# A change to a kernel

A Trainium2 kernel in raw Bass. Each change is traced through the code before it is run; then its result is given, and at the end why.

## The inputs

From the reference program:

~~~python
D_MODEL = 1024
BATCH = 1
SEQ = 1024
DEPTH = 2
EPS = 1e-6
D_ATT = D_MODEL // 2
D_HY = D_MODEL - D_ATT
ATT_HEADS = 4
ATT_V_DIM = D_ATT // ATT_HEADS
ATT_QK_DIM = ATT_V_DIM // 2
ROPE_DIM = ATT_QK_DIM // 4
ROPE_THETA = 500000.0
Q_BLOCK = 128
HY_SHORT_CONV = 3
HY_EMB_BANDS = 16
HY_EMB_DIM = 1 + 2 * HY_EMB_BANDS
HY_FILTER_FF = 64
HY_TARGET = 1e-2
HY_FAST_DECAY = 0.3
HY_SLOW_DECAY = 1.5
HY_MIN_DECAY = math.log(HY_TARGET) / HY_SLOW_DECAY
HY_MAX_DECAY = math.log(HY_TARGET) / HY_FAST_DECAY
IN_EVEN = 3 * D_ATT + 3 * D_HY
ML_HEADS = 4
ML_V_DIM = D_MODEL // ML_HEADS
ML_QK_DIM = ML_V_DIM // 2
ML_CHUNK = 128
SHORT_CONV = 3
ML_QK_W = 2 * ML_HEADS * ML_QK_DIM
IN_ODD = ML_QK_W + 2 * D_MODEL + 4 * ML_HEADS
N_GROUPS = 4
EXPERTS_PER_GROUP = 8
N_EXPERTS = N_GROUPS * EXPERTS_PER_GROUP
TOP_K = 2
D_EXPERT = D_MODEL // 2
MOE_BLOCK = 128
N_EVEN = (DEPTH + 1) // 2
N_ODD = DEPTH // 2
kernel_name = 'hybrid_diffattn_hyena_mlstm_hmoe_encoder'
~~~

The reference program's inputs, by name, type and shape:

~~~text
x: float32 [1, 1024, 1024]
mix_norm: float32 [2, 1024]
ffn_norm: float32 [2, 1024]
ev_w_in: float32 [1, 1024, 3072]
ev_q_norm: float32 [1, 64]
ev_k_norm: float32 [1, 64]
ev_lam_q1: float32 [1, 64]
ev_lam_k1: float32 [1, 64]
ev_lam_q2: float32 [1, 64]
ev_lam_k2: float32 [1, 64]
ev_subln: float32 [1, 128]
ev_hy_conv_w: float32 [1, 3, 1536]
ev_hy_conv_b: float32 [1, 1536]
ev_hy_f_w1: float32 [1, 33, 64]
ev_hy_f_b1: float32 [1, 64]
ev_hy_f_freq: float32 [1, 64]
ev_hy_f_w2: float32 [1, 64, 64]
ev_hy_f_b2: float32 [1, 64]
ev_hy_f_w3: float32 [1, 64, 1024]
ev_hy_skip: float32 [1, 512]
ev_w_out: float32 [1, 1024, 1024]
od_w_in: float32 [1, 1024, 3088]
od_conv_w: float32 [1, 3, 1024]
od_conv_b: float32 [1, 1024]
od_gate_b: float32 [1, 16]
od_out_norm: float32 [1, 1024]
od_w_out: float32 [1, 1024, 1024]
moe_wg: float32 [2, 1024, 4]
moe_bg: float32 [2, 4]
moe_we: float32 [2, 1024, 32]
moe_be: float32 [2, 32]
moe_w1: float32 [2, 32, 1024, 512]
moe_w3: float32 [2, 32, 1024, 512]
moe_w2: float32 [2, 32, 512, 1024]
~~~

## The kernel

This version passes the check below. Parts that the changes do not touch are left out, as marked.

~~~python
from contextlib import ExitStack
import numpy as np
import concourse.bass as bass
from concourse import mybir
F32 = mybir.dt.float32
F32R = mybir.dt.float32r
I32 = mybir.dt.int32
ALU = mybir.AluOpType
ACT = mybir.ActivationFunctionType
AX = mybir.AxisListType.X
P = 128
D = 1024
T = 1024
NT = T // P
KD = D // P
HALF = 512
EPS = 1e-6
AH = 4
DK = 64
# ... lines 20 to 22 left out
HC = 512 // P
FF = 64
EMB = 33
NF = 4
MH = 4
MV = 256
MVA = MV + 1
GROWS = 36
NEG = -1e30
KSCALE = 128 ** -0.5
NG = 4
EG = 8
NE = NG * EG
# ... lines 36 to 38 left out
NBLKP = 48
EMPTY = 2048
RING = 3
S_ATT, S_HY, S_OUT0, S_MOE0 = 0, 3, 6, 8
# ... lines 43 to 52 left out
def build(nc, I, out):
    ctx = ExitStack()
    with ctx:
# ... lines 56 to 68 left out
        def take(n):
            assert n <= POOL, n
            return pool[:n]
# ... lines 72 to 79 left out
        def sb(stack, name, shape, dt=F32, side=None):
            return stack.enter_context(nc.sbuf_tensor(name, shape, dt, side=side))
# ... lines 82 to 84 left out
        def sb_pair(stack, name, shape):
            at = -(-nc.sbuf_base // 32) * 32
            t = sb(stack, name, shape)
            return t, nc.alloc_sbuf_tensor_at(name + "_rest", shape, F32R, offset=at)
        ring, ring_rest = sb_pair(ctx, "ring", [P, RING, 4096])
# ... lines 90 to 95 left out
        xnT, xnL = sb_pair(ctx, "xnT", [P, KD, T])
        psum = ctx.enter_context(nc.psum_tensor("psum", [P, 8, 512], F32))
# ... lines 98 to 124 left out
        def load_chunk(sp, n):
            src = chunk_src(n)
            sp.dma_start(chunk_dst(n % RING, src), src).then_inc(chunk_in[n % RING], 16)
            issued[n % RING] = n // RING + 1
        def refill(sp, first, last, done, each):
            for n in range(first, last):
                if n + RING < S_END:
                    sp.wait_ge(done, each * (n - first + 1))
                    load_chunk(sp, n + RING)
# ... lines 134 to 139 left out
        def rest_of(out, whole, high):
            return nc.vector.tensor_tensor(out, whole, high.bitcast(F32), ALU.subtract)
        def split_product(dst, lhs, rhs, start, stop):
            nc.tensor.matmul(dst, lhs[0], rhs[0], start=start, stop=False)
            nc.tensor.matmul(dst, lhs[0], rhs[1], start=False, stop=False)
            return nc.tensor.matmul(dst, lhs[1], rhs[0], start=False, stop=stop)
        @phase
        def first_norm(src, gain):
            (gain_in, squared, mean_ok, root_ok, recip_ok, xn_ok, tr_lo, tr_hi, copied_lo, copied_hi) = take(10)
            x_in = pool[10:10 + NT // 2]
            with ExitStack() as st:
# ... lines 151 to 157 left out
                rows = src.rearrange("(j p) d -> p j d", p=P)
# ... lines 159 to 394 left out
        def attention(q, kH, kL, v, o):
            (scored, max_neg, expd, comb, turned_lo, turned_hi, wt_lo, wt_hi, summed, o_copied, lam_in, lam_ok,
             chain, q_high, q_rest) = take(15)
            with ExitStack() as st:
# ... lines 399 to 411 left out
                def pair(u):
                    b = 2 * (u % 3)
                    return psum[:, b:b + 2, :].rearrange("p a b -> p (a b)")
                with nc.Block() as block:
# ... lines 416 to 420 left out
                    def _(pe):
                        def scores(i, half):
# ... lines 423 to 429 left out
                            for n, (qs, ks) in enumerate(products):
                                for c in range(2):
                                    rows = slice(c * DK, (c + 1) * DK)
# ... lines 433 to 558 left out
        def out_route(name, yT, hs, head_gain, s0, xsrc, xdst, layer, slots, slot_gate, ctrl, xg):
# ... lines 560 to 565 left out
            with ExitStack() as st:
# ... lines 567 to 590 left out
                at = [0]
# ... lines 592 to 607 left out
                se = t("se", [P, 2, NT, EG])
# ... lines 609 to 613 left out
                both = t("both", [P, NT + 1, NE], F32R)
# ... lines 615 to 629 left out
                whole = plain[:].rearrange("p c k n -> p (c k n)")[:, 16 * (P + 3 * NBLKP):]
# ... lines 631 to 638 left out
                rows = xsrc.rearrange("(j p) d -> p j d", p=P)
                dst = xdst.rearrange("(j p) d -> p j d", p=P)
# ... lines 641 to 656 left out
                with nc.Block() as block:
# ... lines 658 to 735 left out
                    def _(pe):
                        def turn_y(j, half):
# ... lines 738 to 744 left out
                            for k in range(4):
                                at = (4 * half + k) * P
# ... lines 747 to 771 left out
                        def logits(j):
# ... lines 773 to 776 left out
                            at = j * (NG + NE)
# ... lines 778 to 811 left out
                    def _(act):
# ... lines 813 to 825 left out
                        def h_squares(j):
# ... lines 827 to 830 left out
                            for h in range(MH):
                                ins = nc.scalar.activation(h_sq[:, head(h)], hs[:, j, head(h)], ACT.Square,
# ... lines 833 to 839 left out
                        def move(j):
# ... lines 841 to 843 left out
                            nc.scalar.copy(xt[:, j % 2, 0:4, :], bank4(XT)).then_inc(copied_lo, 1)
# ... lines 845 to 869 left out
                        nc.scalar.copy(upperR[:], upper[:]).then_inc(ready, 1)
                        nc.scalar.copy(onesR[:], ones[:]).then_inc(ready, 1)
                        for j in range(NT):
# ... lines 873 to 879 left out
                            act.wait_ge(added, 2 * j + 2)
# ... lines 881 to 893 left out
                    def _(dve):
                        V = nc.vector
                        did = Tally(chain)
                        def step(ins):
                            dve.wait_ge(chain, did(ins))
# ... lines 899 to 915 left out
                        def h_scale(j):
# ... lines 917 to 922 left out
                            for h in range(MH):
                                ins = V.scalar_tensor_tensor(out=hs[:, j, head(h)], in0=hs[:, j, head(h)],
                                                             scalar=h_rs[:, j, h:h + 1], in1=h_bc[:, head(h)],
                                                             op0=ALU.mult, op1=ALU.mult)
                            ins.then_inc(h_scaled, 1)
# ... lines 928 to 932 left out
                        def add(j, c):
                            dve.wait_ge(proj, 2 * j + c + 1)
                            if c == 0:
                                dve.wait_ge(x_in[j % 3], 16 * (j // 3 + 1))
                            V.tensor_tensor(xr[:, j % 3, cols(c)], xr[:, j % 3, cols(c)], psum[:, 2 * (j % 2) + c, :],
                                            ALU.add).then_inc(added, 1)
# ... lines 939 to 1019 left out
                        V.tensor_tensor(ex[:, :, NG:NG + 1], mm[:, 1, :].unsqueeze(2), mm[:, 0, :].unsqueeze(2),
                                        ALU.subtract).then_inc(shifted, 1)
# ... lines 1022 to 1085 left out
        def hyena_project(z, yT, xnH, o, gain, post, hidden, consts):
# ... lines 1087 to 1089 left out
            with ExitStack() as st:
# ... lines 1091 to 1094 left out
                acc = sb(st, "conv_acc", [P, 2, T])
# ... lines 1096 to 1103 left out
                STEPS = 3 * HC
# ... lines 1105 to 1110 left out
                def piece(u):
                    return slice((u % 2) * 512, (u % 2 + 1) * 512)
                def head(h):
                    return slice(h * DV, (h + 1) * DV)
                def block_of(w, i):
                    c, ct = divmod(i, HC)
                    return w(S_HY + c)[:, :, ct * P:(ct + 1) * P]
                def x_piece(n):
                    half, quad = divmod(n, 2)
                    return (slice(None), slice(4 * quad, 4 * quad + 4), slice(half * 512, (half + 1) * 512))
                with nc.Block() as block:
                    @block.sync
                    def _(sp):
                        sp.dma_start(g_bc[:], gain.partition_broadcast(P)).then_inc(gain_in, 16)
                        sp.dma_start(cw[:], I["hy_conv_w"]).then_inc(weights_in, 16)
                        sp.dma_start(cb[:], I["hy_conv_b"]).then_inc(weights_in, 16)
                        for t, src in ((zp, I["c_positions"]), (w1, I["hy_w1"]), (w2, I["hy_w2"]), (fb, I["hy_fb"]),
# ... lines 1128 to 1134 stand in the diff
                            pe.wait_ge(scaled, j + 1)
                            if j >= 2:
                                pe.wait_ge(copied, j - 1)
                            for k in range(AH):
                                last = nc.tensor.transpose(psum[:, TURN + j % 2, k * P:(k + 1) * P],
                                                           o[:, j, k * P:(k + 1) * P], ident[:])
                            last.then_inc(turned, 1)
                        def hidden_layer(u):
                            if u == 0:
                                pe.wait_ge(mlp_in, 16 * 7)
                            if u < 2:
                                pe.wait_ge(copied, NT - 1 + u)
# ... lines 1147 to 1152 left out
                        for i in range(STEPS):
# ... lines 1154 to 1156 left out
                            for half in range(2):
                                ts = slice(half * 512, (half + 1) * 512)
                                for k in range(KD):
                                    if i == 0 and k % 4 == 0:
                                        pe.wait_ge(x_rest, 2 * half + k // 4 + 1)
# ... lines 1162 to 1164 left out
                            last.then_inc(proj, 1)
# ... lines 1166 to 1170 left out
                    def _(act):
# ... lines 1172 to 1174 left out
                        def squares(j):
                            if j >= 2:
                                act.wait_ge(squared, j - 1)
                            for h in range(AH):
                                ins = nc.scalar.activation(sq[:, j % 2, head(h)], o[:, j, head(h)], ACT.Square,
                                                           accum_out=ss[:, j, h:h + 1])
                            ins.then_inc(squared, 1)
# ... lines 1182 to 1184 left out
                        def move(j):
                            act.wait_ge(turned, j + 1)
                            nc.scalar.copy(yT[:, 0:4, j * P:(j + 1) * P],
                                           psum[:, TURN + j % 2, :].rearrange("p (k t) -> p k t", k=4)
                                           ).then_inc(copied, 1)
                        def split_w(i):
                            if i < STEPS:
                                if i % HC == 0:
                                    chunk_wait(act, S_HY + i // HC)
                                if i >= 2:
                                    act.wait_ge(proj, i - 1)
                                nc.scalar.copy(wH[:, i % 2, :, :], block_of(wide, i)).then_inc(w_high, 1)
                        split_w(0)
                        for n in range(4):
                            nc.scalar.copy(xnH[x_piece(n)], xnT[x_piece(n)]).then_inc(x_high, 1)
# ... lines 1200 to 1203 left out
                        for i in range(STEPS):
                            act.wait_ge(proj, i + 1)
# ... lines 1206 to 1217 left out
                            if i == MLP - 2:
                                act.wait_ge(squared, NT)
                                act.dma_start(w3b, I["hy_w3"][1]).then_inc(back_in, 16)
# ... lines 1221 to 1223 left out
                    def _(dve):
# ... lines 1225 to 1239 left out
                        def both_directions():
                            dve.wait_ge(mlp_in, 16 * 7)
                            dve.wait_ge(back_in, 16)
                            for s, op in ((0, ALU.add), (1, ALU.subtract)):
                                rows = slice(s * FF, (s + 1) * FF)
                                nc.vector.tensor_tensor(w3[rows, :], w3[rows, :], w3b[rows, :], op).then_inc(summed, 1)
# ... lines 1246 to 1249 left out
                        def scale(j):
                            dve.wait_ge(root_ok, j + 1)
                            dve.wait_ge(chain, did(nc.vector.reciprocal(rs[:, j, :], sd[:, j, :])))
                            for h in range(AH):
                                ins = nc.vector.scalar_tensor_tensor(out=o[:, j, head(h)], in0=o[:, j, head(h)],
                                                                     scalar=rs[:, j, h:h + 1], in1=g_bc[:, head(h)],
                                                                     op0=ALU.mult, op1=ALU.mult)
                            ins.then_inc(scaled, 1)
# ... lines 1258 to 1263 left out
                        for n in range(4):
                            dve.wait_ge(x_high, n + 1)
                            rest_of(xnL[x_piece(n)], xnT[x_piece(n)], xnH[x_piece(n)]).then_inc(x_rest, 1)
# ... lines 1267 to 1275 left out
                        for i in range(STEPS):
# ... lines 1277 to 1289 left out
                            dst = (z[:, ct, :], a, yT[:, 4 + ct, :])[c]
# ... lines 1291 to 1306 left out
        def hyena_filter(z, zT, hidden, consts, hs, hd, hinv):
# ... lines 1308 to 1311 left out
            with ExitStack() as st:
# ... lines 1313 to 1318 left out
                with nc.Block() as block:
                    @block.tensor
                    def _(pe):
                        def filters(n):
                            par, mt = divmod(n, NF)
                            t0 = par + 2 * mt * P
                            if n >= 2:
                                pe.wait_ge(mixed, 2 * n - 2)
                            for s in range(2):
                                rows = slice(s * FF, (s + 1) * FF)
# ... lines 1329 to 1331 left out
                        def turn(n):
                            par, mt = divmod(n, NF)
# ... lines 1334 to 1352 left out
                    def _(act):
                        def decay(n):
                            if n >= 2:
                                act.wait_ge(mixed, 2 * n - 2)
# ... lines 1357 to 1359 left out
                        for n in range(NT):
                            if n + 1 < NT:
                                decay(n + 1)
                            act.wait_ge(mixed, 2 * n + 2)
# ... lines 1364 to 1367 left out
                            if n == 0:
                                act.wait_ge(sized, 1)
                                nc.scalar.activation(total[0:1, :], hs[0:1, 0, :], ACT.Abs).then_inc(patched, 1)
                            if n % 2 == 0:
                                act.wait_ge(turned, n + 1)
                                nc.scalar.copy(zT[:, n, :], psum[:, 4, :]).then_inc(moved[0], 1)
# ... lines 1374 to 1382 left out
                    def _(dve):
# ... lines 1384 to 1389 left out
                        for n in range(NT):
# ... lines 1391 to 1393 left out
                            nc.vector.tensor_tensor(hs[:, n, :], psum[:, 2 * b, :], dec[:, b, :], ALU.mult
                                                    ).then_inc(mixed, 1)
                            nc.vector.tensor_tensor(hd[:, n, :], psum[:, 2 * b + 1, :], dec[:, b, :], ALU.mult
                                                    ).then_inc(mixed, 1)
                            if n:
                                larger(n - 1)
                            if n % 2:
                                dve.wait_ge(turned, n + 1)
                                nc.vector.tensor_copy(zT[:, n, :], psum[:, 5, :]).then_inc(moved[1], 1)
                        larger(NT - 1)
                        dve.wait_ge(normed, 1)
                        nc.vector.tensor_scalar(row[:], psum[0:1, SUM, :], EPS, None, ALU.add).then_inc(row_ok, 1)
                        dve.wait_ge(normed, 2)
# ... lines 1407 to 1424 stand in the diff
                def order_of(n, what):
                    return 2 * n + what + (n >= 3)
                MID = 6
                RESULTS = 2 * PIECES + 1
                SUMMED = PIECES - 3
                with nc.Block() as block:
                    @block.sync
                    def _(sp):
                        def load_inverse(kt):
                            sp.dma_start(inverse_table(kt), I["c_idft"][:, :, kt, :].rearrange("s p m -> p s m")
                                         ).then_inc(inv_in[kt], 16)
                        for n in range(PIECES):
# ... lines 1437 to 1443 stand in the diff
                        sp.wait_ge(done, order_of(SUMMED, 1) + 1)
                        for kt in range(2):
                            load_inverse(kt)
# ... lines 1447 to 1468 stand in the diff
                                                    inverse_table(kt)[:, s, :], start=(kt == 0 and s < 2),
                                                    stop=(kt == NF - 1 and s >= 2))
                        pe.wait_ge(copied, RESULTS)
                        for kt in range(NF):
                            pe.wait_ge(mixed, kt + 1)
                            pe.wait_ge(inv_in[kt], 16)
                            if kt < NF - 1:
                                for s in range(4):
                                    for ct in range(HC):
                                        inverse((s % 2) * HC + ct, s, kt)
                            else:
                                for i in range(2 * HC):
                                    inverse(i, i // HC, kt)
                                    inverse(i, 2 + i // HC, kt).then_inc(back, 1)
                    @block.scalar
                    def _(act):
# ... lines 1485 to 1490 stand in the diff
                            if t == 0 and kt:
                                act.wait_ge(mixed, kt)
                            keep(order_of(n, 1), K[:, t, :])
                            if n == 2:
                                keep(MID, mid, slice(0, 1))
                                act.wait_ge(skip_in, 16)
                            if 3 <= n < 3 + HC:
                                nc.scalar.activation(z[:, n - 3, :], z[:, n - 3, :], ACT.Copy, scale=skip[:, n - 3:n - 2]
                                                     ).then_inc(skipped, 1)
# ... lines 1500 to 1505 stand in the diff
                            [(0, 2, 1), (1, 3, 1), (2, 0, 1), (3, 1, 1)],
                            [(0, 3, 1), (1, 2, 1), (2, 1, 1), (3, 0, 1)],
                        ]
                        for kt in range(NF):
                            dve.wait_ge(copied, order_of(4 * kt + 3, 1) + 1)
                            if kt:
                                dve.wait_ge(mixed, kt)
# ... lines 1513 to 1546 stand in the diff
                            y = acc[:, i % 2, :]
                            dve.wait_ge(back, i + 1)
                            nc.vector.scalar_tensor_tensor(out=y, in0=psum[:, i, :],
                                                           scalar=hinv[:, ct:ct + 1], in1=z[:, ct, par:T:2],
                                                           op0=ALU.mult, op1=ALU.add).then_inc(added, 1)
                            dve.wait_ge(added, i + 1)
                            g = yT[:, 4 + ct, par:T:2]
                            did(nc.vector.tensor_tensor(g, g, y, ALU.mult))
                end_phase()
        @phase
        def experts(layer, slots, slot_gate, total, xg):
            (idx_ok, x_lo, x_hi, xh_ok, xl_ok, w_high, w_rest, w_used, silu_ok, hid_ok, h_turned, hh_ok, hl_ok,
             y_moved, met, yidx_ok) = take(16)
# ... lines 1560 to 1562 left out
            with ExitStack() as st:
# ... lines 1564 to 1583 left out
                def first(e):
# ... lines 1585 to 1591 left out
                def half_of(w, b, e, c, half):
                    at = c if first(e) else b + c + 1
# ... lines 1594 to 1601 left out
                with nc.Block() as block:
# ... lines 1603 to 1665 left out
                    def _(pe):
                        def product(banks, xh, xl, b, e, c, half, ks):
# ... lines 1668 to 1678 left out
                            for o, bank in enumerate(banks):
                                cols = slice(512 * o, 512 * o + 512)
                                for n, k in enumerate(ks):
                                    ins = nc.tensor.matmul(psum[:, bank, :], xh[:, k, :], w3[1][:, n, cols],
                                                           start=False, stop=(half == 1 and n == len(ks) - 1))
                            ins.then_inc(w_used, 1)
# ... lines 1685 to 1694 left out
                        def turn_hid(e):
                            pe.wait_ge(hid_ok, e + 1)
                            for k in range(4):
                                ins = nc.tensor.transpose(psum[:, 4, k * P:(k + 1) * P],
                                                          hid[:, k * P:(k + 1) * P], ident[:])
                            ins.then_inc(h_turned, 1)
# ... lines 1701 to 1738 left out
                    def _(act):
                        def split(b, e, c, half):
# ... lines 1741 to 1745 left out
                            nc.scalar.copy(half_of(wH, b, e, c, half), raw(e, c, half)).then_inc(w_high, 1)
                        def move_x(e):
                            for half, turned in ((0, x_lo), (1, x_hi)):
                                act.wait_ge(turned, e + 1)
                                nc.scalar.copy(xgH[:, 4 * half:4 * half + 4, :], quarter(half)).then_inc(xh_ok, 1)
# ... lines 1751 to 1761 left out
                        def move_hid(e):
                            act.wait_ge(h_turned, e + 1)
                            nc.scalar.copy(hidH[:], quarter(4)).then_inc(hh_ok, 1)
# ... lines 1765 to 1787 left out
                    def _(dve):
                        def rest(out, whole, high):
                            return nc.vector.tensor_tensor(out, whole, high.bitcast(F32), ALU.subtract)
# ... lines 1791 to 1794 left out
                        def move_x(e):
                            for half in range(2):
                                dve.wait_ge(xh_ok, 2 * e + half + 1)
                                ks = slice(4 * half, 4 * half + 4)
                                ins = rest(xgL[:, ks, :], quarter(half), xgH[:, ks, :])
                            ins.then_inc(xl_ok, 1)
# ... lines 1801 to 1806 left out
                        def move_hid(e):
                            dve.wait_ge(hh_ok, e + 1)
                            rest(hidL[:], quarter(4), hidH[:]).then_inc(hl_ok, 1)
# ... lines 1810 to 1834 left out
        def overflow(layer, slots, slot_gate, ctrl, total):
# ... lines 1836 to 1840 left out
            with ExitStack() as st:
# ... lines 1842 to 1859 left out
                with nc.Block() as block:
# ... lines 1861 to 1889 left out
                    def _(pe):
                        def one(i):
                            pe.wait_ge(got, 16 * (i + 1))
                            for k in range(KD):
                                ins = nc.tensor.transpose(psum[:, k // 4, (k % 4) * P:(k % 4 + 1) * P],
# ... lines 1895 to 1898 left out
                            for c in range(2):
                                wc = w[:, c, :].rearrange("p (k c) -> p k c", k=8)
                                pe.wait_ge(w_in[c], 16 * (i + 1))
                                for k in range(KD):
                                    ins = nc.tensor.matmul(psum[:, 2 + c, :], xgT[:, k, :], wc[:, k, :],
# ... lines 1904 to 1906 left out
                            for k in range(4):
                                ins = nc.tensor.transpose(psum[:, 4, k * P:(k + 1) * P], hid[:, k * P:(k + 1) * P],
# ... lines 1909 to 1913 left out
                            for half in range(2):
                                for k in range(4):
                                    ins = nc.tensor.matmul(psum[:, 5 + half, :], hidT[:, k, :],
# ... lines 1917 to 1946 left out
        def renorm(src, gain):
            (gain_in, squared, mean_ok, root_ok, recip_ok, xn_ok, tr_lo, tr_hi, copied_lo, copied_hi) = take(10)
            x_in = pool[10:10 + NT]
            with ExitStack() as st:
# ... lines 1951 to 1955 left out
                rows = src.rearrange("(j p) d -> p j d", p=P)
# ... lines 1957 to 2038 left out
        def ml_project_qk(qkT, G, xnH):
            (proj, padded, convolved, silued, weights_in, edges, evac, chain, x_high, x_rest, w_high, w_rest,
             gate_high, gate_rest) = take(14)
            with ExitStack() as st:
                up = sb(st, "ml_u_padded", [P, 2, T + 2])
                acc = sb(st, "ml_conv_acc", [P, 2, T])
# ... lines 2045 to 2155 left out
        def ml_project_vo(vA, xnH):
            (proj, evac, staged0, staged1, edges, w_high, w_rest, w_used) = take(8)
            staged = (staged0, staged1)
            with ExitStack() as st:
                so = sb(st, "ml_sigmoid_o", [P, 2, HALF])
# ... lines 2161 to 2228 left out
        def ml_gates(G, cols, colb, apr, qkT, kn):
            (bias_in, rows_ok, shifted, sized, expd, logd, ready, powered, turned, moved, flipped, diag_ok,
             chain, k_turned, k_moved) = take(15)
            with ExitStack() as st:
# ... lines 2233 to 2241 left out
                with nc.Block() as block:
                    @block.sync
                    def _(sp):
                        sp.dma_start(gb[:], I["ml_gate_b"]).then_inc(bias_in, 16)
                    @block.tensor
                    def _(pe):
                        for gate in range(2):
                            for c in range(NT):
                                dst = psum[0:GROWS, 2 * gate + c // 4, (c % 4) * P:(c % 4 + 1) * P]
# ... lines 2251 to 2279 left out
                    def _(act):
# ... lines 2281 to 2286 left out
                        for j in range(NT):
                            act.wait_ge(k_turned, j + 1)
                            nc.scalar.copy(kn[:, j, :], psum[:, 4 + j % 2, :]).then_inc(k_moved, 1)
# ... lines 2290 to 2295 left out
                    def _(dve):
                        V = nc.vector
                        did = Tally(chain)
                        def step(ins):
                            dve.wait_ge(chain, did(ins))
# ... lines 2301 to 2348 left out
        def ml_scan(qkT, kn, vA, cols, colb, apr, hs):
            (s_ok, qc_ok, v_ok, cc_ok, e_ok, w_ok, scw_ok, t_ok, num_ok, h_ok, c_ok, kw_ok, den_ok,
             chain, recip_ok) = take(15)
            with ExitStack() as st:
# ... lines 2353 to 2370 left out
                with nc.Block() as block:
# ... lines 2372 to 2440 left out
                    def _(dve):
# ... lines 2442 to 2458 left out
                        def finish(u):
# ... lines 2460 to 2487 left out
                            if c >= NT // 2:
                                dst = hs[:, n, h * MV:(h + 1) * MV]
                                dve.wait_ge(recip_ok, u + 1)
                                first = (NT - 1 - c) * 2 * MH + (1 - d) * MH + h
                                dve.wait_ge(h_ok, first + 1)
                                V.scalar_tensor_tensor(out=dst, in0=num[:, b, 0:MV], scalar=den[:, b, 1:2],
                                                       in1=dst, op0=ALU.mult, op1=ALU.add).then_inc(h_ok, 1)
# ... lines 2495 to 2503 left out
        first_norm(I["x"], I["mix_norm"][0, :])
        m0 = ctx.enter_context(ExitStack())
        with ExitStack() as mixer:
            with ExitStack() as att:
# ... lines 2508 to 2511 left out
                attention_project(q, kH, kL, v)
                yT, yL = sb_pair(mixer, "yT", [P, KD, T])
                o = yT[:, 4:8, :].rearrange("p k t -> p (k t)").rearrange("p (j c) -> p j c", j=NT)
                attention(q, kH, kL, v, o)
            with ExitStack() as hy:
                z = sb(hy, "z", [P, HC, T])
                hinv = sb(hy, "hinv", [P, HC])
                with ExitStack() as filt:
                    hidden = sb(filt, "hy_hidden", [P, T], side="right")
                    consts = [sb(filt, "hy_w3", [P, 512], side="right"), sb(filt, "hy_delta", [P, 512], side="right"),
                              sb(filt, "hy_tneg", [P, NT], side="right")]
# ... lines 2523 to 2534 stand in the diff
        m0.close()
        renorm(xs, I["mix_norm"][1, :])
        hs = xnT[:].rearrange("p k t -> p (k t)").rearrange("p (j c) -> p j c", j=NT)
        with ExitStack() as ml:
            qkT = sb(ml, "ml_qkT", [P, 8, T])
            G = sb(ml, "ml_G", [P, NT, 4 * GROWS])
            with ExitStack() as proj:
                xnH = sb(proj, "xn_high1", [P, KD, T], F32R, side="right")
                ml_project_qk(qkT, G, xnH)
                vA = sb(ml, "ml_v", [P, NT, MH, MVA])
# ... lines 2545 to 2550 left out
            ml_scan(qkT, kn, vA, cols, colb, apr, hs)
        m1 = ctx.enter_context(ExitStack())
        lists1 = moe_lists(m1, 1)
        out_route("1", None, hs, I["od_out_norm"], S_OUT1, xs, out, 1, *lists1)
# ... lines 2555 to 2561 left out
def constants():
    f = np.float32
    i = np.arange(P)
    c = {
# ... lines 2566 to 2569 left out
        "c_cap_f": np.where(i[:, None] <= i[None, :], 0.0, NEG).astype(f),
        "c_cap_b": np.where(i[:, None] >= i[None, :], 0.0, NEG).astype(f),
    }
    inv = (1.0 / (500000.0 ** (np.arange(0, ROPE, 2, dtype=np.float64) / ROPE))).astype(f)
    ang = (np.arange(T, dtype=f)[:, None] * inv[None, :]).astype(np.float64)
    cos, sin = np.cos(ang), np.sin(ang)
    def tiles(a):
        return np.ascontiguousarray(a.reshape(NT, P, -1).transpose(1, 0, 2)).astype(f)
# ... lines 2578 to 2581 left out
    ang = (f(2.0 * np.pi / T) * np.arange(T, dtype=f)[:, None] * bands[None, :]).astype(np.float64)
    c["c_positions"] = np.ascontiguousarray(
        np.concatenate([t[:, None].astype(np.float64), np.cos(ang), -np.sin(ang)], 1).T).astype(f)
    c["c_delta"] = np.abs(np.linspace(np.log(1e-2) / 1.5, np.log(1e-2) / 0.3, 512, dtype=f))
    c["c_tneg"] = np.ascontiguousarray(-t.reshape(NF, P, 2).transpose(1, 2, 0).reshape(P, NT))
    k = np.arange(512)[:, None]
    m = np.arange(512)[None, :]
    tabs = []
    for par in range(2):
        theta = 2 * np.pi * ((k * (2 * m + par)) % 2048) / 2048
        tabs.append((np.cos(theta), np.sin(theta)))
    sign = (-1.0) ** np.arange(512)
    cs = [tabs[0][0], tabs[1][0], tabs[0][1].copy(), tabs[1][1].copy()]
# ... lines 2595 to 2602 stand in the diff
    turn_of_partition = 16 * np.array([0, 4, 2, 6, 1, 5, 3, 7])[np.arange(P) % 8] + np.arange(P) // 8
    c["c_router"] = np.concatenate([
        np.arange(NG, 0, -1), np.arange(EG, 0, -1), P * (NE - 1 - np.arange(NE)), turn_of_partition - (P / 2 - 0.5),
        np.arange(NBLKP), np.arange(16)]).astype(f)
    c["c_tok"] = np.ascontiguousarray(np.arange(T).reshape(NT, P).T - EMPTY).astype(f)
    return c
def layouts(a):
    r = {
        "x": a["x"].reshape(T, D),
        "mix_norm": a["mix_norm"], "ffn_norm": a["ffn_norm"],
        "ev_w_in": a["ev_w_in"][0], "ev_w_out": a["ev_w_out"][0],
# ... lines 2614 to 2617 left out
        "ev_subln": np.tile(a["ev_subln"], (AH, 1)).reshape(AH * DV),
        "moe_w1": a["moe_w1"].reshape(2 * NE, KD, P, DE).transpose(0, 2, 1, 3).reshape(2 * NE * P, KD * DE),
        "moe_w3": a["moe_w3"].reshape(2 * NE, KD, P, DE).transpose(0, 2, 1, 3).reshape(2 * NE * P, KD * DE),
        "moe_w2": a["moe_w2"].reshape(2 * NE, 4, P, D).transpose(0, 2, 1, 3).reshape(2 * NE * P, 4 * D),
    }
    w = a["ev_hy_conv_w"][0]
    r["hy_conv_w"] = w.reshape(3, 3 * HC, P).transpose(2, 1, 0)
    r["hy_conv_b"] = a["ev_hy_conv_b"][0].reshape(3 * HC, P).T
# ... lines 2626 to 2638 left out
    for n, (src, at) in enumerate(((0, 0), (8, 32), (4, 0), (12, 32))):
# ... lines 2640 to 2659 left out
~~~

## The check

Each version is built for the chip and then run in the instruction-level simulator with its race detector on. The run must end, and the outputs must be finite and agree with the reference within bounds. A version can fail by a data race, a semaphore race, a deadlock, NaN or inf, wrong values, a read of memory that it has not written, or a refusal by the build. The simulator fills memory that was never written with NaN and refuses most reads of bytes that still belong to an earlier tile.

## Change 1, to the kernel above

~~~diff
--- before.py
+++ after.py
@@ -1128,7 +1128,6 @@
                                        (w3, I["hy_w3"][0]), (tneg, I["c_tneg"]),
                                        (delta, I["c_delta"].partition_broadcast(P))):
                             sp.dma_start(t[:], src).then_inc(mlp_in, 16)
-                        refill(sp, S_HY, S_OUT0, proj, HC)
                     @block.tensor
                     def _(pe):
                         def turn(j):
@@ -1407,18 +1406,26 @@
                         nc.vector.reciprocal(hinv[:], psum[:, SUM + 1, 0:HC]).then_inc(row_ok, 1)
                 end_phase()
         @phase
-        def hyena_transform(z, zT, both, Z, hinv, yT):
-            (done, copied, mixed, chain, skip_in, skipped, back, added) = take(8)
+        def hyena_transform(z, zT, zL, bothL, both, Z, hinv, yT):
+            (done, copied, mixed, chain, skip_in, skipped, back, added, x_high, x_rest) = take(10)
             BUFS = 2
             piece_ins, inv_in = pool[12:12 + BUFS], pool[14:14 + NF]
             hs, hd = both[:, 0:NT, :], both[:, NT:2 * NT, :]
             with ExitStack() as st:
-                tab = sb(st, "dft_tables", [P, BUFS, NF, P])
+                tab, tabR = sb_pair(st, "dft_tables", [P, BUFS, 2, NF, P])
                 skip = sb(st, "hy_skip", [P, HC])
                 K = sb(st, "filter_freq", [P, 4, 512])
                 acc = sb(st, "freq_acc", [P, 4, 512])
-                tmp = sb(st, "freq_tmp", [P, 4, 512])
+                tmp = sb(st, "freq_tmp", [P, 2, 512])
                 PIECES = NF * 4
+                PAIRS = [(what, 4 * par + m) for what, par in ((0, 0), (1, 0), (0, 1), (1, 1), (2, 0), (2, 1))
+                         for m in (0, 2)]
+                def high(what):
+                    return ring_rest[:, what, :].rearrange("p (n c) -> p n c", c=512)
+                def whole(what):
+                    return (zT, hs, hd)[what]
+                def rest(what):
+                    return (zL, bothL[:, 0:NT, :], bothL[:, NT:2 * NT, :])[what]
                 def inverse_table(kt):
                     return both[:, 4 * kt:4 * kt + 4, :]
                 mid = Z[0:1, 0, NF - 1, :]
@@ -1437,7 +1444,7 @@
                             if n >= BUFS:
                                 sp.wait_ge(done, order_of(n - BUFS, 1) + 1 + (n - BUFS == 2))
                             kt, t = divmod(n, 4)
-                            sp.dma_start(tab[:, n % BUFS, :, :], I["c_dft"][kt, :, t, :, :]
+                            sp.dma_start(tab[:, n % BUFS, :, :, :], I["c_dft"][kt, :, t, :, :, :]
                                          ).then_inc(piece_ins[n % BUFS], 16)
                             if n == 1:
                                 sp.dma_start(skip[:], I["hy_skip"]).then_inc(skip_in, 16)
@@ -1447,22 +1454,27 @@
                         sp.wait_ge(done, RESULTS)
                         for kt in range(2, NF):
                             load_inverse(kt)
+                        for n in range(S_OUT0, S_OUT0 + RING):
+                            load_chunk(sp, n)
                     @block.tensor
                     def _(pe):
-                        def transform(n, r, what, rows=slice(None)):
+                        def transform(n, r, what, first=True):
                             par = n % 2
                             if r >= 8:
                                 pe.wait_ge(copied, r - 7)
                             for m in range(NF):
-                                last = nc.tensor.matmul(psum[rows, r % 8, :], tab[:, n % BUFS, m, rows],
-                                                        (zT, hs, hd)[what][:, par * NF + m, :], start=(m == 0), stop=(m == NF - 1))
+                                at = par * NF + m
+                                if first and n < 4 and m % 2 == 0:
+                                    pe.wait_ge(x_rest, PAIRS.index((what, at)) + 1)
+                                last = split_product(psum[:, r % 8, :], (tabR[:, n % BUFS, 0, m, :], tabR[:, n % BUFS, 1, m, :]),
+                                                     (high(what)[:, at, :], rest(what)[:, at, :]), m == 0, m == NF - 1)
                             last.then_inc(done, 1)
                         for n in range(PIECES):
                             pe.wait_ge(piece_ins[n % BUFS], 16 * (n // BUFS + 1))
                             transform(n, order_of(n, 0), 0)
                             transform(n, order_of(n, 1), 1 if n % 4 < 2 else 2)
                             if n == 2:
-                                transform(n, MID, 1, slice(0, 1))
+                                transform(n, MID, 1, False)
                         def inverse(i, s, kt):
                             par, ct = divmod(i, HC)
                             return nc.tensor.matmul(psum[:, i, :], Z[:, s, kt, ct * P:(ct + 1) * P],
@@ -1485,6 +1497,8 @@
                         def keep(r, dst, rows=slice(None)):
                             act.wait_ge(done, r + 1)
                             nc.scalar.copy(dst, psum[rows, r % 8, :]).then_inc(copied, 1)
+                        for n, (what, m) in enumerate(PAIRS):
+                            nc.scalar.copy(high(what)[:, m:m + 2, :], whole(what)[:, m:m + 2, :]).then_inc(x_high, 1)
                         for n in range(PIECES):
                             kt, t = divmod(n, 4)
                             keep(order_of(n, 0), Z[:, t, kt, :])
@@ -1500,6 +1514,10 @@
                     @block.vector
                     def _(dve):
                         did = Tally(chain)
+                        for n, (what, m) in enumerate(PAIRS):
+                            dve.wait_ge(x_high, n + 1)
+                            rest_of(rest(what)[:, m:m + 2, :], whole(what)[:, m:m + 2, :], high(what)[:, m:m + 2, :]
+                                    ).then_inc(x_rest, 1)
                         terms = [
                             [(0, 0, 1), (1, 1, 1), (2, 2, -1), (3, 3, -1)],
                             [(0, 1, 1), (1, 0, 1), (2, 3, -1), (3, 2, -1)],
@@ -1513,34 +1531,34 @@
                             q, lo = mid, K[0:1, 3, :]
                             se, so = Z[0:1, 2, kt, :], Z[0:1, 3, kt, :]
                             for s in range(4):
-                                dst = acc if s == 0 else tmp
-                                for o in range(4):
-                                    zi, ki, _s = terms[o][s]
-                                    n = did(nc.vector.tensor_tensor(dst[:, o, :], Z[:, zi, kt, :], K[:, ki, :],
-                                                                    ALU.mult))
-                                dve.wait_ge(chain, n)
-                                if kt == 0:
-                                    zero = (2, 3) if s < 2 else (0, 1)
-                                    for o in zero:
-                                        n = did(nc.vector.memset(dst[0:1, o, :], 0.0))
-                                    if s == 2:
-                                        did(nc.vector.tensor_tensor(tmp[0:1, 2, :], se, q, ALU.mult))
-                                        n = did(nc.vector.tensor_tensor(tmp[0:1, 3, :], se, lo, ALU.mult))
-                                    if s == 3:
-                                        did(nc.vector.scalar_tensor_tensor(out=tmp[0:1, 2, :], in0=so, scalar=-1.0,
-                                                                           in1=lo, op0=ALU.mult, op1=ALU.mult))
-                                        n = did(nc.vector.tensor_tensor(tmp[0:1, 3, :], so, q, ALU.mult))
+                                for pair in ((0, 1), (2, 3)):
+                                    dst = [acc[:, o, :] if s == 0 else tmp[:, o % 2, :] for o in pair]
+                                    for o, to in zip(pair, dst):
+                                        zi, ki, _s = terms[o][s]
+                                        n = did(nc.vector.tensor_tensor(to, Z[:, zi, kt, :], K[:, ki, :], ALU.mult))
                                     dve.wait_ge(chain, n)
-                                if s:
-                                    for o in range(4):
-                                        op = ALU.add if terms[o][s][2] > 0 else ALU.subtract
-                                        into = Z[:, o, kt, :] if s == 3 else acc[:, o, :]
-                                        ins = nc.vector.tensor_tensor(into, acc[:, o, :], tmp[:, o, :], op)
-                                        if s == 3 and o == 3:
-                                            ins.then_inc(mixed, 1)
-                                        else:
-                                            n = did(ins)
-                                    dve.wait_ge(chain, n)
+                                    if kt == 0:
+                                        if pair == ((2, 3) if s < 2 else (0, 1)):
+                                            for to in dst:
+                                                n = did(nc.vector.memset(to[0:1, :], 0.0))
+                                        elif s == 2:
+                                            did(nc.vector.tensor_tensor(tmp[0:1, 0, :], se, q, ALU.mult))
+                                            n = did(nc.vector.tensor_tensor(tmp[0:1, 1, :], se, lo, ALU.mult))
+                                        elif s == 3:
+                                            did(nc.vector.scalar_tensor_tensor(out=tmp[0:1, 0, :], in0=so, scalar=-1.0,
+                                                                               in1=lo, op0=ALU.mult, op1=ALU.mult))
+                                            n = did(nc.vector.tensor_tensor(tmp[0:1, 1, :], so, q, ALU.mult))
+                                        dve.wait_ge(chain, n)
+                                    if s:
+                                        for o, to in zip(pair, dst):
+                                            op = ALU.add if terms[o][s][2] > 0 else ALU.subtract
+                                            into = Z[:, o, kt, :] if s == 3 else acc[:, o, :]
+                                            ins = nc.vector.tensor_tensor(into, acc[:, o, :], to, op)
+                                            if s == 3 and o == 3:
+                                                ins.then_inc(mixed, 1)
+                                            else:
+                                                n = did(ins)
+                                        dve.wait_ge(chain, n)
                         dve.wait_ge(skipped, HC)
                         for i in range(2 * HC):
                             par, ct = divmod(i, HC)
@@ -2523,12 +2541,13 @@
                     with ExitStack() as proj:
                         hyena_project(z, yT, sb(proj, "xn_high", [P, KD, T], F32R, side="right"), o, I["ev_subln"],
                                       1.0 - (0.8 - 0.6), hidden, consts)
-                    zT = sb(hy, "zT", [P, NT, 512])
+                    zT, zL = sb_pair(hy, "zT", [P, NT, 512])
                     both = xnT[:].rearrange("p k t -> p (k t)").rearrange("p (n c) -> p n c", c=512)
                     hs, hd = both[:, 0:NT, :], both[:, NT:2 * NT, :]
                     hyena_filter(z, zT, hidden, consts, hs, hd, hinv)
                 Z = sb(hy, "Z", [P, 4, NF, 512])
-                hyena_transform(z, zT, both, Z, hinv, yT)
+                bothL = xnL[:].rearrange("p k t -> p (k t)").rearrange("p (n c) -> p n c", c=512)
+                hyena_transform(z, zT, zL, bothL, both, Z, hinv, yT)
             lists0 = moe_lists(m0, 0)
             out_route("0", yT, None, None, S_OUT0, I["x"], xs, 0, *lists0)
         moe(0, xs, *lists0)
@@ -2595,8 +2614,10 @@
     for s in (2, 3):
         cs[s][0, :] = sign
     fwd = np.stack([a.T for a in cs])
-    c["c_dft"] = np.ascontiguousarray(
-        fwd.reshape(4, NF, P, NF, P).transpose(3, 2, 0, 1, 4)).astype(f)
+    exact = fwd.astype(f)
+    high = (exact.view(np.uint32) + np.uint32(0x800) & np.uint32(0xfffff000)).view(f)
+    parts = np.stack([high, exact - high], 1)
+    c["c_dft"] = np.ascontiguousarray(parts.reshape(4, 2, NF, P, NF, P).transpose(4, 3, 0, 1, 2, 5)).astype(f)
     inv = np.stack(cs) * (4.0 / 2048)
     inv[:, 0, :] /= 2
     c["c_idft"] = np.ascontiguousarray(inv.reshape(4, NF, P, 512).transpose(0, 2, 1, 3)).astype(f)
~~~

### Trace

1. Hunks in order.
- Hunk 1: `refill(sp, S_HY, S_OUT0, proj, HC)` leaves `hyena_project`, with its `proj` waits and the loads of chunks 6, 7, 8.
- Hunk 2: new arguments `zL`, `bothL`; semaphores `x_high`, `x_rest`; `tab, tabR` as a pair [P,2,2,4,128]; `tmp` shrinks to [P,2,512]; `PAIRS`, `high`, `whole`, `rest`.
- Hunk 3: the table DMA gains a dimension.
- Hunk 4: chunks 6..8 load at the end of the sync stream; `transform` uses `split_product` on `tabR`, `ring_rest`, `zL`/`bothL`; MID writes 128 PSUM partitions.
- Hunk 5: 12 ScalarE copies into `ring_rest`.
- Hunk 6: 12 VectorE subtractions into `zL`/`bothL`.
- Hunk 7: the mixing loop works in pairs on `tmp[:, o % 2]`.
- Hunk 8: `zT, zL = sb_pair(...)`, `bothL` from `xnL`.
- Hunk 9: `c_dft` holds a high part and a rest.

2. Semaphores. `take(10)` gives pool[0:10], `piece_ins` pool[12:14], `inv_in` pool[14:18]. The three ranges are disjoint.

3. Ring contents. S_HY=3, S_OUT0=6, RING=3. The removed refill ran n=3,4,5 and loaded chunks 6,7,8 into slots 0,1,2. The new loop `range(S_OUT0, S_OUT0 + RING)` loads the same three. `chunk_in[slot]` receives the same +16 and `issued` ends at 6//3+1=3. Are the chunk loads ordered after the readers of the high parts? They follow `sp.wait_ge(done, RESULTS)`, RESULTS=33, the last forward product. ScalarE's writes and VectorE's reads of the ring precede it through `x_high` → `x_rest` → TensorE, which waits up to `x_rest` 12 (step 5). The loads may outlive the phase, as prefetches counted on `chunk_in`; `chunk_wait` and `end_phase` are left out. Does `high()` overwrite live weights? Chunks 3..5 are read only in `hyena_project`, two phases earlier, and no load is in flight with the refill gone. Slot size is 4096 = 8×512, so `high(what)` is [P,8,512].

4. Table shape. `fwd` is (4,512,512); `parts` is (4,2,512,512), reshaped to (s,part,mt,mp,kt,kp). `transpose(4,3,0,1,2,5)` gives (kt,mp,s,part,mt,kp). The old `transpose(3,2,0,1,4)` of (s,mt,mp,kt,kp) gave (kt,mp,s,mt,kp), the same with `part` inserted. `I["c_dft"][kt, :, t, :, :, :]` is [P,2,4,128], equal to `tab[:, n % BUFS]`. In `high`, `+` binds before `&`, so the value is rounded at bit 12; `exact - high` is the exact remainder. The DMA is float32 into the F32 name `tab`, so the sync queue performs no cast. TensorE reads those bytes as `tabR`, never written under that name. The wait `piece_ins[n % 2] >= 16*(n//2+1)` orders the bytes. How the simulator treats a read through the alias is not shown, and the Trainium skill does not say. The rest part of the table is not rounded to float32r.

5. `PAIRS` and TensorE waits. PAIRS = (0,0),(0,2),(1,0),(1,2),(0,4),(0,6),(1,4),(1,6),(2,0),(2,2),(2,4),(2,6).
- n=0, par 0: what 0 waits 1, 2; what 1 waits 3, 4.
- n=1, par 1: what 0 at 4, 6 waits 5, 6; what 1 waits 7, 8.
- n=2: what 0 waits 1, 2; what 2 waits 9, 10; MID (what 1, par 0) was covered by 3, 4.
- n=3: what 0 waits 5, 6; what 2 at 4, 6 waits 11, 12.
Each copy spans `m:m + 2`, so odd m is covered by the wait of the even m before it. Every index lookup exists in the list, and n≥4 needs no new wait.

6. In-place rest. `zL` lies on `zT`, `bothL` on `both`. ScalarE copies pair n from `whole`, `x_high` becomes n+1. VectorE waits `x_high >= n+1`, then overwrites the same columns with whole − high, elementwise at equal addresses. ScalarE's next copy reads other columns. `rest_of(xnL[...], xnT[...], xnH[...])` has this form with an F32R output. Is `whole` read after being overwritten? `transform` now reads only `high` and `rest`; the final stage reads `z`, `hinv`, `yT`. `split_product` forms tH·xH + tH·xL + tL·xH, leaving out only the low×low term.

7. Inverse tables over `both`. Tables 0, 1 cover `both[:, 0:8]`, the `hs` rest, loaded after `done >= order_of(13,1)+1` = 29. The last use of what 1 is n=13 (13%4=1), r=28, completion count 29. VectorE's writes there (pairs 3,4,7,8) precede it. Tables 2, 3 cover `hd` and wait for 33. Both loads land after their readers.

8. MID. r=6, bank 6, now 128 partitions, as float32r operands take the full column group. No other result uses bank 6 before r=14, which waits `copied >= 7`, the MID keep. `keep(MID, mid, slice(0, 1))` reads row 0 only, the same value as before. Table reuse: n=4 waits order_of(2,1)+1+1 = 7, which includes MID. Each result has one `start=True` (m=0, first matmul) and one `done` increment, 33 in all.

9. ScalarE neighbours. The 12 copies wait on nothing inside the phase; their sources come from `hyena_filter`, a phase earlier. VectorE waits only on `x_high`, TensorE on `x_rest`, `keep` on `done`. No cycle forms.

10. Mixing loop, kt=0.
- s=0: pair (0,1) writes acc 0,1; the `elif` arms do not fire; pair (2,3) writes acc 2,3 and zeroes row 0, matching `zero = (2, 3)`.
- s=1: pair (0,1) fills tmp 0,1 and adds; pair (2,3) zeroes row 0 and combines.
- s=2,3: pair (0,1) zeroes row 0. Pair (2,3) writes the special row into tmp 0,1, the old tmp 2,3. The old code left these rows unzeroed too.
Does writing Z at s=3 disturb a later read? Pair (0,1) reads Z3 (terms (3,3),(3,2)) and writes Z0, Z1. Pair (2,3) reads Z1 or Z0? The printed terms for o=2: (0,2),(1,3),(2,0),(3,1); o=3: (0,3),(1,2),(2,1),(3,0). At s=3 both read Z3, and `so` is Z3 row 0, read before the o=3 write behind a chain wait. `mid` is Z[0:1,0,3], read only at kt=0, which writes kt=0 columns. Reuse of tmp: pair (2,3) starts after `dve.wait_ge(chain, n)` on the adds of pair (0,1). The o=3 instruction signals `mixed`, and the next kt waits `mixed >= kt` before touching acc or tmp. `mixed` fires after the o=0,1 writes (chain-waited) and o=2 in the same in-order stream, as in the unchanged arrangement of increments. At kt=3 the final stage's reuse of acc sits behind `back`, which follows `mixed >= 4`.

11. Space. `tab` grows from 2×4×128×4 = 4096 B to 8192 B; `tmp` shrinks from 8192 B to 4096 B. The net is zero, and the `_rest` tensors are aliases. `sb_pair` takes `at` from `nc.sbuf_base` rounded to 32, a left-side allocation as for `zT` and `tab`.

12. Weighing. No certain fault appears: counts, shapes, constants and term order agree. The riskiest new access is the load of chunks 6..8 over the high parts, closed by `sp.wait_ge(done, RESULTS)`. The remaining doubt is DMA-written bytes read as float32r through `tabR`, which a builder check could refuse; the pre-rounded high part suggests only legality of values, and the deciding code is not printed. The forecast is a pass.

Verdict before the run: it passes the check (chance of passing: 66 in 100).

### Result

The version read memory that it had not written, or went out of bounds.

~~~text
RuntimeError: Attempt to read data for sbuf tensor dft_tables_rest_5029 (id: 81) accessed memory that's potentially conflicting with
  - dft_tables (line 81, 
~~~

## Why change 1 failed

Another version passed the same check. Against the failing version:

~~~diff
--- before.py
+++ after.py
@@ -1407,7 +1407,7 @@
                 end_phase()
         @phase
         def hyena_transform(z, zT, zL, bothL, both, Z, hinv, yT):
-            (done, copied, mixed, chain, skip_in, skipped, back, added, x_high, x_rest) = take(10)
+            (done, copied, mixed, chain, skip_in, skipped, back, added, x_high, x_rest, tab_ok) = take(11)
             BUFS = 2
             piece_ins, inv_in = pool[12:12 + BUFS], pool[14:14 + NF]
             hs, hd = both[:, 0:NT, :], both[:, NT:2 * NT, :]
@@ -1470,7 +1470,7 @@
                                                      (high(what)[:, at, :], rest(what)[:, at, :]), m == 0, m == NF - 1)
                             last.then_inc(done, 1)
                         for n in range(PIECES):
-                            pe.wait_ge(piece_ins[n % BUFS], 16 * (n // BUFS + 1))
+                            pe.wait_ge(tab_ok, n + 1)
                             transform(n, order_of(n, 0), 0)
                             transform(n, order_of(n, 1), 1 if n % 4 < 2 else 2)
                             if n == 2:
@@ -1497,11 +1497,19 @@
                         def keep(r, dst, rows=slice(None)):
                             act.wait_ge(done, r + 1)
                             nc.scalar.copy(dst, psum[rows, r % 8, :]).then_inc(copied, 1)
+                        def cast(n):
+                            if n < PIECES:
+                                act.wait_ge(piece_ins[n % BUFS], 16 * (n // BUFS + 1))
+                                nc.scalar.copy(tabR[:, n % BUFS, :, :, :], tab[:, n % BUFS, :, :, :]).then_inc(tab_ok, 1)
                         for n, (what, m) in enumerate(PAIRS):
+                            if n in (2, 6):
+                                cast(n // 4)
                             nc.scalar.copy(high(what)[:, m:m + 2, :], whole(what)[:, m:m + 2, :]).then_inc(x_high, 1)
                         for n in range(PIECES):
                             kt, t = divmod(n, 4)
                             keep(order_of(n, 0), Z[:, t, kt, :])
+                            if n:
+                                cast(n + 1)
                             if t == 0 and kt:
                                 act.wait_ge(mixed, kt)
                             keep(order_of(n, 1), K[:, t, :])
~~~

`sb_pair` gives `tab` and `tabR` the same bytes under two names. The change loads the table with `sp.dma_start(tab[:, n % BUFS, :, :, :], ...)` and TensorE reads `tabR[:, n % BUFS, 0, m, :]`; nothing writes under `tabR`. At the first `split_product` of n=0 the bytes belong to `dft_tables`, and the read as `dft_tables_rest` is refused. The rule comes from the simulator and its message: for most reads, this matmul's among them, bytes are readable only under the name that last wrote them. `xnL`, `zL`, `bothL` are safe because `rest_of` writes under them first, and `ring_rest` because of the ScalarE copies into `high(what)`.

The repair adds `cast(n)`: after the `piece_ins` wait, `nc.scalar.copy(tabR[...], tab[...])` rewrites the slot under `tabR`, and TensorE waits `tab_ok >= n + 1`. Casts run as 0, 1 (PAIRS n=2, 6), then 2 to 15, giving 16 increments. The failing version already ordered DMA and matmul through `piece_ins`, so the copy transfers ownership and writes the values as float32r; it removes no race.

Chip: not run. The bytes would be present; the Trainium skill, "DMA: Bandwidth & Descriptors", says a float32r destination always counts as a cast, but not what TensorE does with uncast float32 bytes.

The trace in hindsight. Step 4 found the fact, "TensorE reads those bytes as `tabR`, never written under that name", then dropped it with "How the simulator treats a read through the alias is not shown". The check's text states that most reads of bytes still belonging to an earlier tile are refused, and `sb_pair` shows two tensors at one offset; every other printed alias is written under its reading name first. Step 12 recast the doubt as a builder refusal and forecast a pass. Its "the deciding code is not printed" passes over what is printed: `sb_pair`, the DMA into `tab` and the read of `tabR`.

Step 10 holds: "At s=3 both read Z3" is true, since all four s=3 terms have zi=3, so Z0 and Z1, written by pair (0,1), are read by no term at s=3. Step 8's full-column-group remark is not needed: `psum[:, r % 8, :]` sets the 128 partitions.

To carry over. When a change makes an engine read a buffer through an alias at the same address (`sb_pair`, `alloc_sbuf_tensor_at`), find an instruction that writes those bytes under the alias before the first read, and again after every DMA into the other name; for most reads, a DMA into the other name with a correct semaphore wait does not satisfy the simulator.
